# A change to a kernel

A Trainium2 kernel in raw Bass for eight cores. Each change is traced through the code before it is run; then its result is given, and at the end why.

## The inputs

From the reference program:

~~~python
D_MODEL = 1024
BATCH = 8
SEQ = 4096
DEPTH = 2
PLE_DIM = 256
N_MIXERS = 2
N_GLA_LAYERS = (DEPTH + 1) // 2
N_SWA_LAYERS = DEPTH // 2
GLA_HEADS = 4
GLA_DK = D_MODEL // 2 // GLA_HEADS
GLA_DV = D_MODEL // GLA_HEADS
GLA_LOWRANK = 16
GLA_TAU = 16.0
GLA_CHUNK = 64
GLA_IN_COLS = 2 * GLA_HEADS * GLA_DK + 2 * GLA_HEADS * GLA_DV + GLA_LOWRANK
SWA_HEAD_DIM = 64
SWA_Q_HEADS = D_MODEL // SWA_HEAD_DIM
SWA_KV_HEADS = 4
SWA_WINDOW = 128
SWA_BLOCK = 128
SWA_IN_COLS = (SWA_Q_HEADS + 2 * SWA_KV_HEADS) * SWA_HEAD_DIM
D_FF = 4 * D_MODEL
DEEPNORM_ALPHA = (2.0 * DEPTH) ** 0.25
DEEPNORM_BETA = (8.0 * DEPTH) ** -0.25
LN_EPS = 1e-5
RMS_EPS = 1e-5
kernel_name = 'hybrid_gla_swa_sink_deepnorm'
def setup_inputs(seed: int = 0) -> dict:
    key = jax.random.key(seed)
    ks = jax.random.split(key, 22)
    nrm = jax.random.normal
    f32 = jnp.float32
    D = D_MODEL
    x = nrm(ks[0], (BATCH, SEQ, D), f32)
    p = nrm(ks[1], (DEPTH, BATCH, SEQ, PLE_DIM), f32)
    gla_w_in = nrm(ks[2], (N_GLA_LAYERS, D, GLA_IN_COLS), f32) * D ** -0.5
    gla_w_gk_up = nrm(ks[3], (N_GLA_LAYERS, GLA_LOWRANK, GLA_HEADS * GLA_DK), f32) * GLA_LOWRANK ** -0.5
    gla_b_gk = 0.1 * nrm(ks[4], (N_GLA_LAYERS, GLA_HEADS * GLA_DK), f32)
    gla_norm_g = 1.0 + 0.02 * nrm(ks[5], (N_GLA_LAYERS, GLA_DV), f32)
    gla_w_out = nrm(ks[6], (N_GLA_LAYERS, GLA_HEADS * GLA_DV, D), f32) * (GLA_HEADS * GLA_DV) ** -0.5 * DEEPNORM_BETA
    swa_w_qkv = nrm(ks[7], (N_SWA_LAYERS, D, SWA_IN_COLS), f32) * D ** -0.5
    swa_b_qkv = 0.02 * nrm(ks[8], (N_SWA_LAYERS, SWA_IN_COLS), f32)
    swa_sinks = 0.5 * nrm(ks[9], (N_SWA_LAYERS, SWA_Q_HEADS), f32)
    swa_w_out = nrm(ks[10], (N_SWA_LAYERS, SWA_Q_HEADS * SWA_HEAD_DIM, D), f32) * (SWA_Q_HEADS * SWA_HEAD_DIM) ** -0.5 * DEEPNORM_BETA
    swa_b_out = 0.02 * nrm(ks[11], (N_SWA_LAYERS, D), f32)
    mlp_w_up = nrm(ks[12], (DEPTH, D, D_FF), f32) * D ** -0.5
    mlp_w_down = nrm(ks[13], (DEPTH, D_FF, D), f32) * D_FF ** -0.5 * DEEPNORM_BETA
    ln1_g = 1.0 + 0.02 * nrm(ks[14], (DEPTH, D), f32)
    ln1_b = 0.02 * nrm(ks[15], (DEPTH, D), f32)
    ln2_g = 1.0 + 0.02 * nrm(ks[16], (DEPTH, D), f32)
    ln2_b = 0.02 * nrm(ks[17], (DEPTH, D), f32)
    ple_w_proj = nrm(ks[18], (DEPTH, PLE_DIM, D), f32) * PLE_DIM ** -0.5
    ple_w_gate = nrm(ks[19], (DEPTH, D, D), f32) * D ** -0.5
    ple_b_gate = 0.02 * nrm(ks[20], (DEPTH, D), f32)
    return {'x': x, 'p': p,
            'gla_w_in': gla_w_in, 'gla_w_gk_up': gla_w_gk_up, 'gla_b_gk': gla_b_gk,
            'gla_norm_g': gla_norm_g, 'gla_w_out': gla_w_out,
            'swa_w_qkv': swa_w_qkv, 'swa_b_qkv': swa_b_qkv, 'swa_sinks': swa_sinks,
            'swa_w_out': swa_w_out, 'swa_b_out': swa_b_out,
            'mlp_w_up': mlp_w_up, 'mlp_w_down': mlp_w_down,
            'ln1_g': ln1_g, 'ln1_b': ln1_b, 'ln2_g': ln2_g, 'ln2_b': ln2_b,
            'ple_w_proj': ple_w_proj, 'ple_w_gate': ple_w_gate, 'ple_b_gate': ple_b_gate}
~~~

## The kernel

This version passes the check below. Parts that the changes do not touch are left out, as marked.

~~~python
from contextlib import ExitStack
import numpy as np
import concourse.bass as bass
import concourse.mybir as mybir
from concourse.bass_utils import run_bass_kernel_spmd
F32 = mybir.dt.float32
BF16 = mybir.dt.bfloat16
AF = mybir.ActivationFunctionType
ALU = mybir.AluOpType
D = 1024
SEQ = 4096
NB = 8
G = 512
NT = G // 128
NG = SEQ // G
NJ = 2 * NG
UW = 4096
ALPHA = float((2.0 * 2) ** 0.25)
LN_EPS = 1e-5
RMS_EPS = 1e-5
GLA_TAU = 16.0
HALF_LN = -0.6931471805599453
QSCALE = float(128 ** -0.5)
SLOTS = 7
def _fm(W):
    K, M = W.shape
    kc, mc = K // 128, M // 128
    return np.ascontiguousarray(W.reshape(kc, 128, mc, 128).transpose(1, 2, 0, 3)).reshape(128, mc * kc * 128)
def _tm(W, width):
    K, M = W.shape
    kc, nh = K // 128, M // width
    return np.ascontiguousarray(W.reshape(kc, 128, nh, width).transpose(1, 2, 0, 3)).reshape(128, nh * kc * width)
def _hperm():
    cols = []
    for c in range(2):
        for j in range(4):
            for hd in (8 * c + j, 8 * c + 4 + j):
                cols.extend(range(hd * 64, hd * 64 + 64))
    return np.array(cols)
# ... lines 40 to 43 left out
UNITS = (L0_UNITS, L1_UNITS)
NU = L0_N + L1_N
SM_BGK, SM_BQ, SM_BK, SM_SNK, SM_ROW, SM_LNC = 0, 4, 12, 14, 22, 278
SM_W = SM_LNC + 64
# ... lines 48 to 90 left out
def prep_core(x, p):
    T = x.shape[0]
    ng = T // G
    xt = np.ascontiguousarray(x.reshape(ng, G, 8, 128).transpose(0, 3, 2, 1)).reshape(ng, 128, 8 * G)
    pt = np.ascontiguousarray(p.reshape(2, ng, G, 2, 128).transpose(0, 1, 4, 3, 2)).reshape(2, ng, 128, 2 * G)
    return dict(x=np.ascontiguousarray(x), xt=xt, pt=pt)
def layer_of(j):
    return j // NG
def group_of(j):
    return j % NG
def on_act(kind, *key):
    if kind == "up":
        return key[1] % 4 != 3
    if kind == "tr":
        return key[2] % 2 == 1
    if kind == "nrm":
        return key[2] % 2 == 0
    if kind in ("v", "hp"):
        return key[1] % 2 == 0
    return key[1] % 2 == 1
SHARED_UP = 4
HALVED = ("up", "tr", "nrm", "v", "hp", "hc", "ot")
def up_steps(j, m0, m1):
    return [[("up", j, m)] for m in range(m0, m1)]
def down_steps(j):
    out = [[("dn", j, half, uu, t)] for half in range(2) for uu in range(4) for t in range(NT)]
    for t in range(1, NT):
        out[-NT + t].append(("rst", j, 2, t - 1))
    out[-2].append(("nrm", j, 2, 0))
    out[-1].append(("nrm", j, 2, 1))
    return out
def post_steps(j):
    out = [(("rst", j, 2, 3), 0), (("nrm", j, 2, 2), 0), (("nrm", j, 2, 3), 0)]
    for q in range(4):
        out.append((("tr", j, 2, q), 0.5 if q else 4.0))
        out.append((("res", j, 2, q), 0))
    hand = layer_of(j) == 0
    for i in range(2 * NT):
        out.append((("gt", j, i // 2, i % 2), 0.8 if i else 2.0))
        if i:
            out.append((("gb", j, (i - 1) // 2, (i - 1) % 2), 0))
        if hand and i and i % 2 == 0:
            out.append((("hc", j, i // 2 - 1), 0))
        if hand and i > 3 and i % 2 == 0:
            out.append((("hp", j, i // 2 - 2), 0.2))
    out.append((("gb", j, NT - 1, 1), 1.0))
    if j + 1 < NJ:
        out.append((("lp", j + 1), 0))
    if hand:
        out += [(("hc", j, NT - 1), 0), (("hp", j, NT - 2), 0.3), (("hp", j, NT - 1), 2.0)]
    return out
def tail_steps(j, last_half):
    out = last_half
    out += [(("res", j, 1, 0), 0), (("nrm", j, 1, 3), 0), (("res", j, 1, 1), 0)]
    out += [(("tr", j, 1, q), 0.5 if q else 3.0) for q in range(4)]
    out += [(("res", j, 1, 2), 0), (("res", j, 1, 3), 0)]
    return out
def wo_steps(j, t):
    out = [(("wo", j, t, 0), 0.7), (("wo", j, t, 1), 0.7)]
    if t:
        out.insert(1, (("nrm", j, 1, t - 1), 0))
    out.append((("rst", j, 1, t), 0))
    return out
def dense0_steps(j):
    out = [(("gkl", j), 0.6), (("da", j, 0), 0.6), (("da", j, 1), 0)]
    out += [(("v", j, 0, 0), 0.6), (("db", j, 0), 0), (("db", j, 1), 0), (("v", j, 1, 0), 0.6), (("dc", j, 0), 0), (("dc", j, 1), 0)]
    out += [(("v", j, t, 0), 0.6) for t in (2, 3)]
    out += [((k, j, hd), 0.6) for hd in (0, 1) for k in ("q", "k")]
    out += [(("da", j, 2), 0), (("da", j, 3), 0)]
    out += [(("v", j, 0, 1), 0.6), (("db", j, 2), 0), (("db", j, 3), 0), (("v", j, 1, 1), 0.6), (("dc", j, 2), 0), (("dc", j, 3), 0)]
    out += [(("v", j, t, 1), 0.6) for t in (2, 3)]
    out += [((k, j, hd), 0.6) for hd in (2, 3) for k in ("q", "k")]
    out.append((("lh", j), 0))
    late = []
    for half in range(2):
        for t in range(NT):
            out += [(("ra", j, t, half), 0.6)] + late
            late = [(("rb", j, t, half), 0)]
    return out + late
def scan0_steps(j):
    out = [(("kh", j, 0), 0.8), (("ab", j, 0), 0.8), (("kh", j, 1), 0.6), (("ab", j, 1), 0.8)]
    for t in range(NT):
        out += [(("c1", j, t), 1.0), (("c2", j, t), 0), (("sb", j, t), 0)]
        if t:
            proj = wo_steps(j, t - 1)
            out += [(proj[0][0], 1.0)] + proj[1:-2] + [(("og", j, t), 0), (proj[-2][0], 0.3), proj[-1]]
        else:
            out += [(("og", j, t), 0)]
        if t + 2 < NT:
            out += [(("ab", j, t + 2), 1.0), (("kh", j, t + 2), 0.4)]
        out.append((("ot", j, t), 1.2 if t else 2.2))
    last = wo_steps(j, NT - 1)
    last[0] = (last[0][0], 1.5)
    return tail_steps(j, out + last)
def pre1_steps(j):
    out = [(("lh", j), 0)]
    out += [(("q1", j, cc), 1.0) for cc in range(8)]
    out += [(("k1", j, m), 1.0) for m in range(2)]
    out += [(("v1", j, t), 0.8) for t in range(NT)]
    out += [(("bo", j, t), 0) for t in range(NT)]
    nu = 2 * NT
    for u in range(nu + 1):
        if u < nu:
            out.append((("sc", j, u, 0), 1.0))
        if u:
            out += [(("va", j, u - 1), 1.0), (("vb", j, u - 1), 0)]
        if u > 2:
            t, half = (u - 3) // 2, (u - 3) % 2
            out.append((("wo", j, t, half), 0.2))
            if half:
                out.append((("rst", j, 1, t), 0))
            elif t:
                out.append((("nrm", j, 1, t - 1), 0))
        if u:
            out.append((("vc", j, u - 1), 0))
        if u < nu:
            out.append((("sc", j, u, 1), 1.0))
    out.append((("kv", j), 0))
    last = wo_steps(j, NT - 1)
    last[0] = (last[0][0], 1.5)
    return tail_steps(j, out + last)
def woven(main, side, ahead):
    total = sum(gap for _, gap in side)
    rate = (len(main) - ahead) / total if total else 0
    out, at, due = [], 0, 0.0
    for step, gap in side:
        due += gap * rate
        while at < int(due + 1e-6):
            out += main[at]
            at += 1
        out.append(step)
    for m in main[at:]:
        out += m
    return out
def pre_steps(j):
    if layer_of(j):
        return pre1_steps(j)
    dense = dense0_steps(j)
    if j == 2:
        dense = [(step, gap / 4) for step, gap in dense]
    return dense + scan0_steps(j)
def by_group(side):
    out = []
    for step, gap in side:
        if gap or not out:
            out.append([])
        out[-1].append(step)
    return out
def first_jobs():
    out = [("lx", 0), ("lx", 1)] + [s for s, _ in dense0_steps(0)]
    out.insert(out.index(("v", 0, 2, 1)), ("lp", 0))
    out += woven(by_group(dense0_steps(1)), scan0_steps(0), 2)
    out += woven(up_steps(0, 0, 16), scan0_steps(1), 1)
    for k in range(SHARED_UP):
        for group in up_steps(1, 4 * k, 4 * k + 4) + (up_steps(0, 16 + 4 * k, 20 + 4 * k) if k < 4 else []):
            out += group
    for group in down_steps(0):
        out += group
    return out
def whole_order():
    out = first_jobs()
    casts = 0
    for j in range(1, NJ):
        side = [(("lx", j + 1), 0)] + post_steps(j - 1)
        if j + 1 < NJ:
            side += pre_steps(j + 1)
        else:
            side = side[1:]
        main = up_steps(j, 4 * SHARED_UP if j == 1 else 0, 32) + down_steps(j)
        if 2 <= j < 7:
            for at in (4, 16, 28, 40, 52):
                if casts < L1_N:
                    main[at].append(("bg", casts))
                    casts += 1
        out += woven(main, side, 3)
    assert casts == L1_N
    return out + [s for s, _ in post_steps(NJ - 1)]
def unit_of(step):
    kind, j = step[0], step[1] if len(step) > 1 else None
    if j == 1 and (kind in ("v", "q", "k", "ra", "wo") or kind == "up" and step[2] < 4 * SHARED_UP):
        j = 0
    if kind == "up":
        return j, f"up{step[2] // 4}"
    if kind == "dn":
        return j, f"dn{step[2] * 4 + step[3]}"
    if kind == "gt":
        return j, f"gt{step[3]}"
    if kind == "v":
        return j, f"v{step[3]}"
    if kind in ("q", "k"):
        return j, f"{kind}0"
    if kind == "ra":
        return j, f"r{step[3]}"
    if kind == "wo":
        return j, f"wo{step[3]}"
    if kind == "q1":
        return j, f"q{step[2] // 4}"
    if kind in ("k1", "v1"):
        return j, "kv0"
    return None
def block_id(unit):
    j, name = unit
    return UNITS[layer_of(j)][name.rstrip("0123456789")] + int(name.lstrip("abcdefghijklmnopqrstuvwxyz")) + (L0_N if layer_of(j) else 0)
def ring_plan(order):
    first, last = {}, {}
    for i, step in enumerate(order):
        u = unit_of(step)
        if u is not None:
            first.setdefault(u, i)
            last[u] = i
    place, behind = {}, {}
    free = [(-1, s) for s in range(SLOTS)]
    for u in sorted(first, key=first.get):
        at, slot = min(free)
        free.remove((at, slot))
        place[u] = slot
        behind.setdefault(at, []).append(u)
        free.append((last[u], slot))
    return place, behind, first
class Reached:
    def __init__(self):
        self.value = {}
    def __call__(self, name, n):
        if n <= self.value.get(name, 0):
            return False
        self.value[name] = n
        return True
PE_SEMS = ["up", "dn", "tr", "gt", "pj", "hp", "gkl", "da", "v", "q", "k", "ra", "ab", "kh", "c1", "c2", "ot", "wo", "q1", "k1", "v1", "sc", "va"]
DVE_SEMS = ["ini", "up", "dn", "bst", "mv", "nmr", "nrm", "tr", "gt", "pj", "gb", "hc", "hp", "gkl", "db", "v", "q", "k", "rb", "ab", "sf", "og", "ot",
            "wo", "q1", "v1", "sc", "vd", "vc", "car"]
ACT_SEMS = ["ini", "relu", "up", "lnv", "rst", "nrm", "tr", "res", "gt", "hc", "hp", "da1", "da", "dx", "db", "v", "ra", "kh", "ssq", "lns", "c1", "sb", "ot", "k1", "sc", "vl", "vb"]
POOL_SEMS = ["ini", "rm", "res", "dc", "rb", "bo", "sc", "kv"]
def build_nc():
    order = whole_order()
    place, behind, first = ring_plan(order)
    kept = {}
    for i, step in enumerate(order):
        if step[0] in ("v", "q", "k", "ra") and step[1] == 1:
            kept.setdefault(unit_of(step), i)
    store_at = {}
    for u, i in first.items():
        store_at.setdefault(kept.get(u, i), []).append(u)
    seen, fresh = set(), set()
    for u in sorted(first, key=first.get):
        if layer_of(u[0]) == 0 and block_id(u) not in seen:
            seen.add(block_id(u))
            fresh.add(u)
# ... lines 338 to 348 left out
    def stores_before(u):
        return stored[u]
    number, count = {}, {}
    for step in order:
        names = [step]
        if step[0] in HALVED:
# ... lines 355 to 358 left out
    def N(kind, *key):
        return number.get((kind,) + key, 0)
    def evicted(kind, *key):
        if on_act(kind, *key):
            return "act_" + kind, N(kind + "A", *key)
        return "dve_" + kind, N(kind + "D", *key)
    dn_number = {}
    for step in order:
        if step[0] == "dn" and step[3] == 3:
            dn_number[step[1], step[2], step[4]] = len(dn_number) + 1
    def dn_count(j, half, t):
        return dn_number[j, half, t]
    ups = [step for step in order if step[0] == "up"]
    lnr_uses = []
    for step in order:
# ... lines 374 to 379 left out
    x_d = nc.dram_tensor("x", [SEQ, D], F32, kind="ExternalInput").ap()
    xt_d = nc.dram_tensor("xt", [NG, 128, 8 * G], F32, kind="ExternalInput").ap()
    pt_d = nc.dram_tensor("pt", [2, NG, 128, 2 * G], F32, kind="ExternalInput").ap()
    ws_d = nc.dram_tensor("ws", [NU, 128, UW], F32, kind="ExternalInput").ap()
    wpj_d = nc.dram_tensor("wpj", [2, 128, 2048], F32, kind="ExternalInput").ap()
    lnr_d = nc.dram_tensor("lnr", [4, 128, 2 * D], F32, kind="ExternalInput").ap()
    bor_d = nc.dram_tensor("bor", [128, D], F32, kind="ExternalInput").ap()
    wgl_d = nc.dram_tensor("wgl", [128, 256], F32, kind="ExternalInput").ap()
    wgu_d = nc.dram_tensor("wgu", [128, 512], F32, kind="ExternalInput").ap()
    sm_d = nc.dram_tensor("small", [128, SM_W + 256], F32, kind="ExternalInput").ap()
    bgr_d = nc.dram_tensor("bgr", [128, 2 * D], F32, kind="ExternalInput").ap()
    y_d = nc.dram_tensor("y", [SEQ, D], F32, kind="ExternalOutput").ap()
    wsb_d = nc.dram_tensor("wsb", [NU, 128, UW], BF16).ap()
    h1_d = nc.dram_tensor("hmid", [SEQ, D], F32).ap()
    xt1_d = nc.dram_tensor("xtmid", [NG, 128, 8 * G], BF16).ap()
    bos_d = nc.dram_tensor("bos", [128, D], F32).ap()
    st = ExitStack()
    with st:
        def sb(name, shape, dt):
            return st.enter_context(nc.sbuf_tensor(name, shape, dt))
        h_tok = [sb(f"h{c}", [128, NT, D], F32) for c in range(2)]
        xT = [sb(f"xT{c}", [128, 8, G], BF16) for c in range(2)]
        NAR = 32
# ... lines 403 to 420 left out
        mask2 = sb("mask2", [128, 2, 128], BF16)
# ... lines 422 to 433 left out
        ps = [st.enter_context(nc.psum_tensor(f"ps{i}", [128, 512], F32)) for i in range(8)]
        psb = [p_[:].bitcast(BF16) for p_ in ps]
        S = {}
        for e, kinds in (("pe", PE_SEMS), ("dve", DVE_SEMS), ("act", ACT_SEMS), ("pool", POOL_SEMS)):
            for k in kinds:
                S[f"{e}_{k}"] = st.enter_context(nc.semaphore(f"{e}_{k}"))
# ... lines 440 to 442 left out
        for n in dma_names:
            S[n] = st.enter_context(nc.semaphore(n))
        A_Q, A_K, A_V, A_G, A_X, A_KH, A_A, A_OG, A_S, A_P = 0, 4, 8, 16, 24, 24, 28, 30, 16, 8
        def blk(c, i, n=1):
            return ar[c][:, i * 512:(i + n) * 512]
        def xin(c, kc):
            return blk(c, A_X + kc)
        def gate(c, t):
            return blk(c, A_G + 2 * t, 2)
        def p_blk(c, u, kt, hl):
            return blk(c, A_P + (u % 4) * 4 + kt * 2 + hl)
        def heads(ap):
            return ap.rearrange("p (j i) -> p j i", j=4)
        def slot_of(step):
            return ring[place[unit_of(step)]]
        def load_of(step):
            return landed[unit_of(step)]
        def chain(j):
            return j % 2
        def ln_col(j, w):
            return SM_LNC + layer_of(j) * 32 + (w - 1) * 16
        def half_of(i):
            return slice(i * 512, (i + 1) * 512)
        def tile_of(t):
            return slice(t * 128, (t + 1) * 128)
        side = {}
        turn = 0
        for step in order:
# ... lines 471 to 487 left out
        def bank_of(step):
            if step[0] == "up":
                return step[2] % 4
            if step[0] == "dn":
                return step[4]
            return side[step]
        def input_ready(j):
            return ("lx" if layer_of(j) == 0 else "lm") + str(chain(j)), 16 * (group_of(j) // 2 + 1)
        def hid_ready(j, m):
            return (("act_up", N("upA", j, m)), ("dve_up", N("upD", j, m)))
        def rows_ready(j, t):
            return f"lh{chain(j)}{t}", 16 * (j // 2 + 1)
        def normed(j, w):
            return N("trA", j, w, 3), N("trD", j, w, 2)
        last_gt = lambda j: N("gt", j, NT - 1, 1)
        with nc.Block() as block:
            @block.tensor
            def _(pe):
                due = Reached()
                empty = {b: ("dve_ini", 0) for b in range(8)}
                for step in order:
# ... lines 509 to 788 left out
                    elif kind == "sc":
# ... lines 790 to 792 left out
                        if due("dve_q1", N("q1", j, 7)):
                            pe.wait_ge(S["dve_q1"], N("q1", j, 7))
                        if due("act_k1", N("k1", j, 1)):
                            pe.wait_ge(S["act_k1"], N("k1", j, 1))
                        if due("dve_car", 1):
                            pe.wait_ge(S["dve_car"], 1)
                        if due("pool_kv", N("kv", j - 1)):
                            pe.wait_ge(S["pool_kv"], N("kv", j - 1))
                        for hl in range(2):
                            name, n = empty[b0 + hl]
                            if due(name, n):
                                pe.wait_ge(S[name], n)
                        for hl in range(2):
                            pp = slice(hl * 64, hl * 64 + 64)
                            q_ap = heads(blk(c, cp * 4, 4)[pp, :])[:, :, tile_of(t)]
                            ins = pe.matmul(ps[b0 + hl][:], lhsT=kT[pp, cp, tile_of(t + kt)], rhs=q_ap, start=True, stop=True)
                            empty[b0 + hl] = ("act_sc", 2 * N(*step) - 1 + hl)
                        ins.then_inc(S["pe_sc"], 1)
                    elif kind == "va":
                        _, j, u = step
                        c, b0 = chain(j), bank_of(step)
                        t, cp = u // 2, u % 2
                        if due("dve_v1", N("v1", j, t)):
                            pe.wait_ge(S["dve_v1"], N("v1", j, t))
                        if due("dve_sc", N("sc", j, u, 1)):
                            pe.wait_ge(S["dve_sc"], N("sc", j, u, 1))
                        if due("pool_sc", N("sc", j, u, 1)):
                            pe.wait_ge(S["pool_sc"], N("sc", j, u, 1))
                        for b in (b0, b0 + 1):
                            name, n = empty[b]
                            if due(name, n):
                                pe.wait_ge(S[name], n)
                        for kt in range(2):
                            for hl in range(2):
                                vc = cp * 192 + hl * 128
                                pe.matmul(ps[b0][hl * 64:hl * 64 + 64, :], lhsT=v_sb[:, t + kt, vc:vc + 64], rhs=p_blk(c, u, kt, hl), start=(kt == 0), stop=(kt == 1))
                        for kt in range(2):
                            for hl in range(2):
                                vc = cp * 192 + 64
                                ins = pe.matmul(ps[b0 + 1][hl * 64:hl * 64 + 64, :], lhsT=v_sb[:, t + kt, vc:vc + 64], rhs=p_blk(c, u, kt, hl), start=(kt == 0), stop=(kt == 1))
                        empty[b0] = ("dve_vc", N("vc", j, u))
                        empty[b0 + 1] = ("dve_vd", N("va", j, u))
                        ins.then_inc(S["pe_va"], 1)
            @block.vector
            def _(dve):
# ... lines 838 to 844 left out
                dve.wait_ge(S["c_small"], 16)
                dve.tensor_scalar(out=nbgk[:], in0=small[:, SM_BGK:SM_BGK + 4], scalar1=-1.0, scalar2=None, op0=ALU.mult).then_inc(S["dve_ini"], 1)
                xnb_free = {t: ("pe_tr", 0) for t in range(NT)}
                halves = 0
                for step in order:
                    kind = step[0]
                    if kind == "up" and not on_act(*step):
                        _, j, m = step
                        c, b = chain(j), bank_of(step)
                        if due("act_relu", N(*step)):
                            dve.wait_ge(S["act_relu"], N(*step))
                        dve.tensor_tensor(out=blk(c, m), in0=tmpa[m % 2][:], in1=ps[b][:], op=ALU.mult).then_inc(S["dve_up"], 1)
                    elif kind == "dn" and step[3] == 3:
                        _, j, half, uu, t = step
# ... lines 859 to 862 left out
                        if due("pool_res", N("res", j, 1, t)):
                            dve.wait_ge(S["pool_res"], N("res", j, 1, t))
                        dve.scalar_tensor_tensor(out=hs, in0=hs, scalar=ALPHA, in1=ps[b][:], op0=ALU.mult, op1=ALU.add).then_inc(S["dve_dn"], 1)
                        n = dn_count(j, half, t)
                        if due("dve_dn", n):
# ... lines 868 to 874 left out
                    elif kind == "nrm":
                        _, j, w, t = step
                        c = chain(j)
                        if due("act_rst", N("rst", j, w, t)):
                            dve.wait_ge(S["act_rst"], N("rst", j, w, t))
                        dve.tensor_scalar(out=nmr[c][:, t:t + 1], in0=mv[c][:, t, 0:1], scalar1=rstd[c][:, t:t + 1], scalar2=-1.0, op0=ALU.mult, op1=ALU.mult).then_inc(S["dve_nmr"], 1)
                        if not on_act(*step):
                            name, n = xnb_free[t]
                            if due(name, n):
                                dve.wait_ge(S[name], n)
                            dve.tensor_scalar(out=xnb[:, t, :], in0=h_tok[c][:, t, :], scalar1=mv[c][:, t, 0:1], scalar2=rstd[c][:, t:t + 1], op0=ALU.subtract, op1=ALU.mult).then_inc(S["dve_nrm"], 1)
                        xnb_free[t] = ("pe_tr", N("tr", j, w, 3))
                    elif kind == "tr" and not on_act(*step):
# ... lines 888 to 908 left out
                    elif kind == "gb":
# ... lines 910 to 913 left out
                        if due("act_gt", N("gt", j, t, half)):
                            dve.wait_ge(S["act_gt"], N("gt", j, t, half))
                        if due("pe_pj", N(*step)):
                            dve.wait_ge(S["pe_pj"], N(*step))
                        dve.scalar_tensor_tensor(out=sg[:], in0=sg[:], scalar=1.0, in1=ps[b][:], op0=ALU.add, op1=ALU.mult).then_inc(S["dve_pj"], 1)
                        if due("pool_res", N("res", j, 2, t)):
                            dve.wait_ge(S["pool_res"], N("res", j, 2, t))
                        if due("dve_pj", N(*step)):
                            dve.wait_ge(S["dve_pj"], N(*step))
                        dve.scalar_tensor_tensor(out=hs, in0=sg[:], scalar=0.5, in1=hs, op0=ALU.mult, op1=ALU.add).then_inc(S["dve_gb"], 1)
                    elif kind == "hc":
                        _, j, t = step
# ... lines 926 to 944 left out
                    elif kind == "db":
                        _, j, hd = step
                        X, E = fbuf[(hd % 2) * 2], fbuf[(hd % 2) * 2 + 1]
# ... lines 948 to 964 left out
                    elif kind == "k":
                        _, j, hd = step
                        if due("pe_k", N(*step)):
                            dve.wait_ge(S["pe_k"], N(*step))
                        dve.tensor_tensor(out=blk(chain(j), A_K + hd), in0=ps[bank_of(step)][:], in1=fbuf[(hd % 2) * 2][:], op=ALU.mult).then_inc(S["dve_k"], 1)
                    elif kind == "rb":
                        _, j, t, half = step
                        sg = fbuf[(half * NT + t) % 4]
                        if due("act_ra", N("ra", j, t, half)):
                            dve.wait_ge(S["act_ra"], N("ra", j, t, half))
                        dve.scalar_tensor_tensor(out=sg[:], in0=sg[:], scalar=1.0, in1=ps[bank_of(("ra", j, t, half))][:], op0=ALU.add, op1=ALU.mult).then_inc(S["dve_rb"], 1)
                    elif kind == "ab":
                        _, j, t = step
                        if due("pool_ini", 2):
                            dve.wait_ge(S["pool_ini"], 2)
                        if due("pe_ab", N(*step)):
                            dve.wait_ge(S["pe_ab"], N(*step))
                        dve.tensor_tensor(out=heads(blk(chain(j), A_A + t % 2)), in0=heads(ps[bank_of(step)][:]), in1=mask2[:, 1:2, :].broadcast_to([128, 4, 128]), op=ALU.mult).then_inc(S["dve_ab"], 1)
                    elif kind == "c2":
                        _, j, t = step
# ... lines 985 to 987 left out
                        if due("pool_dc", N("dc", j, 3)):
                            dve.wait_ge(S["pool_dc"], N("dc", j, 3))
                        if due("dve_ini", 2):
                            dve.wait_ge(S["dve_ini"], 2)
# ... lines 992 to 1003 left out
                    elif kind == "og":
# ... lines 1005 to 1009 left out
                        if due("pool_rb", N("rb", j, t, 1)):
                            dve.wait_ge(S["pool_rb"], N("rb", j, t, 1))
                        if due("pe_ot", N("ot", j, t) - 1):
                            dve.wait_ge(S["pe_ot"], N("ot", j, t) - 1)
# ... lines 1014 to 1018 left out
                    elif kind == "ot" and not on_act(*step):
                        _, j, t = step
                        c = chain(j)
                        if due("sx" + str(c), 16 * (j // 2)):
                            dve.wait_ge(S["sx" + str(c)], 16 * (j // 2))
                        if due("pe_ot", N(*step)):
                            dve.wait_ge(S["pe_ot"], N(*step))
                        dve.tensor_copy(out=xT[c][:, :, tile_of(t)], in_=psb[bank_of(step)].rearrange("p (k i) -> p k i", k=8)).then_inc(S["dve_ot"], 1)
                    elif kind == "wo":
# ... lines 1028 to 1035 left out
                        if due("pool_bo", N("bo", j, t)):
                            dve.wait_ge(S["pool_bo"], N("bo", j, t))
                        dve.scalar_tensor_tensor(out=hs, in0=hs, scalar=ALPHA, in1=ps[b][:], op0=ALU.mult, op1=ALU.add).then_inc(S["dve_wo"], 1)
                        if due("dve_wo", N(*step)):
                            dve.wait_ge(S["dve_wo"], N(*step))
# ... lines 1041 to 1046 left out
                    elif kind == "q1":
                        _, j, cc = step
                        if due("pe_q1", N(*step)):
                            dve.wait_ge(S["pe_q1"], N(*step))
                        dve.tensor_scalar(out=blk(chain(j), cc), in0=ps[bank_of(step)][:], scalar1=small[:, SM_BQ + cc:SM_BQ + cc + 1], scalar2=0.125, op0=ALU.add, op1=ALU.mult).then_inc(S["dve_q1"], 1)
                    elif kind == "k1" and step == ("k1", NG, 0):
                        if due("act_sb", N("sb", NG - 1, NT - 1)):
                            dve.wait_ge(S["act_sb"], N("sb", NG - 1, NT - 1))
                        if due("pe_c2", N("c2", NG - 1, NT - 1)):
                            dve.wait_ge(S["pe_c2"], N("c2", NG - 1, NT - 1))
                        dve.memset(v_sb, 1.0).then_inc(S["dve_car"], 1)
                        dve.wait_ge(S["dve_car"], 1)
                        for i in (0, 2, 3, 5):
                            dve.memset(v_sb[:, 0, i * 64:(i + 1) * 64], 0.0)
                        dve.memset(kT[:, :, 0:128], 0.0).then_inc(S["dve_car"], 1)
                    elif kind == "v1":
                        _, j, t = step
                        if due("pe_v1", N(*step)):
                            dve.wait_ge(S["pe_v1"], N(*step))
                        if due("dve_car", 2):
                            dve.wait_ge(S["dve_car"], 2)
                        if due("c_rows", 32):
                            dve.wait_ge(S["c_rows"], 32)
                        if due("pool_kv", N("kv", j - 1)):
                            dve.wait_ge(S["pool_kv"], N("kv", j - 1))
                        dve.tensor_tensor(out=v_sb[:, t + 1, :].rearrange("p (c a e) -> p c a e", c=2, a=3)[:, :, 0:3:2, :], in0=ps[bank_of(step)][:, 0:256].rearrange("p (c a e) -> p c a e", c=2, a=2),
                                          in1=small[:, SM_ROW:SM_ROW + 256].rearrange("p (c a e) -> p c a e", c=2, a=2), op=ALU.add).then_inc(S["dve_v1"], 1)
                    elif kind == "sc":
                        _, j, u, kt = step
                        pb = p_blk(chain(j), u, kt, 0)
                        if due("pool_ini", 3):
                            dve.wait_ge(S["pool_ini"], 3)
                        if due("act_sc", 2 * N(*step) - 1):
                            dve.wait_ge(S["act_sc"], 2 * N(*step) - 1)
                        dve.tensor_tensor(out=heads(pb), in0=heads(pb), in1=mask2[:, kt:kt + 1, :].broadcast_to([128, 4, 128]), op=ALU.mult).then_inc(S["dve_sc"], 1)
                    elif kind == "va":
                        _, j, u = step
                        b0, cp, dn = bank_of(step), u % 2, fbuf[(u % 2) * 2]
                        if due("act_ini", 1):
                            dve.wait_ge(S["act_ini"], 1)
                        if due("pe_va", N(*step)):
                            dve.wait_ge(S["pe_va"], N(*step))
                        dve.tensor_tensor(out=heads(dn[:]), in0=heads(ps[b0 + 1][:]), in1=esink[:, cp * 4:(cp + 1) * 4].unsqueeze(2).broadcast_to([128, 4, 128]), op=ALU.add).then_inc(S["dve_vd"], 1)
                    elif kind == "vc":
                        _, j, u = step
                        c, b0, cp, dn = chain(j), bank_of(("va", j, u)), u % 2, fbuf[(u % 2) * 2]
                        if due("act_vb", N("vb", j, u)):
                            dve.wait_ge(S["act_vb"], N("vb", j, u))
                        dve.tensor_tensor(out=xT[c][:, cp * 4:(cp + 1) * 4, tile_of(u // 2)], in0=heads(ps[b0][:]), in1=heads(dn[:]), op=ALU.mult).then_inc(S["dve_vc"], 1)
            @block.scalar
            def _(act):
                due = Reached()
                act.wait_ge(S["c_small"], 16)
                act.activation(out=esink[:], in_=small[:, SM_SNK:SM_SNK + 8], func=AF.Exp).then_inc(S["act_ini"], 1)
                act.wait_ge(S["c_bo"], 16)
                act.mul(out=lnr[:, 1, :], in_=lnr[:, 0, :], mul=1.0 / ALPHA).then_inc(S["act_ini"], 1)
                xnb_free = {t: ("pe_tr", 0) for t in range(NT)}
                for step in order:
                    kind = step[0]
                    if kind == "up":
                        _, j, m = step
                        c, b, i = chain(j), bank_of(step), m % 2
# ... lines 1109 to 1115 left out
                        if on_act(*step):
                            if due("act_relu", N(*step)):
                                act.wait_ge(S["act_relu"], N(*step))
                            act.activation(out=blk(c, m), in_=tmpa[i][:], func=AF.Square).then_inc(S["act_up"], 1)
                    elif kind == "rst":
                        _, j, w, t = step
# ... lines 1122 to 1152 left out
                    elif kind == "res":
                        _, j, w, t = step
                        c = chain(j)
                        if due("dve_nmr", N("nrm", j, w, t)):
                            act.wait_ge(S["dve_nmr"], N("nrm", j, w, t))
                        if not on_act("nrm", j, w, t):
                            if due("dve_nrm", N("nrmD", j, w, t)):
# ... lines 1160 to 1185 left out
                    elif kind == "da":
                        _, j, hd = step
                        X = fbuf[(hd % 2) * 2]
# ... lines 1189 to 1195 left out
                        if hd < 2 and j == 1:
                            if due("pool_rb", N("rb", 0, NT - 1, 1)):
                                act.wait_ge(S["pool_rb"], N("rb", 0, NT - 1, 1))
                        if due("pe_da", N(*step)):
                            act.wait_ge(S["pe_da"], N(*step))
# ... lines 1201 to 1204 left out
                    elif kind == "dc":
                        _, j, hd = step
                        X, E = fbuf[(hd % 2) * 2], fbuf[(hd % 2) * 2 + 1]
# ... lines 1208 to 1305 left out
            def _(pool):
                due = Reached()
                def cast_blocks(units):
                    for u in units:
                        slot = place[u]
                        if u in fresh:
                            pool.dma_start(out=ring[slot][:], in_=ws_d[block_id(u)]).then_inc(S[f"cast{slot}"], 16)
                def rows_next(turn):
                    if turn < len(lnr_uses):
                        if lnr_uses[turn][0] == "bo":
                            pool.dma_start(out=lnr[:, 0, :], in_=bos_d[:, :]).then_inc(S["lnr"], 16)
                        else:
                            _, j, w = lnr_uses[turn]
                            pool.dma_start(out=lnr[:].rearrange("p a d -> p (a d)"), in_=lnr_d[layer_of(j) * 2 + w - 1]).then_inc(S["lnr"], 16)
                pool.dma_start(out=wgl[:].rearrange("p k j -> p (k j)"), in_=wgl_d[:, :]).then_inc(S["c_wgl"], 16)
                pool.dma_start(out=wub[:], in_=wgu_d[:, :]).then_inc(S["c_wub"], 16)
                pool.dma_start(out=blk(0, A_X, 8), in_=xt_d[0]).then_inc(S["lx0"], 16)
                cast_blocks(behind[-1][:3])
                pool.wait_ge(S["dve_ini"], 1)
                pool.affine_select(out=identb[:], in_=identb[:], pattern=[[-1, 128]], compare_op=ALU.is_equal, fill=0.0, base=0, channel_multiplier=1).then_inc(S["pool_ini"], 1)
                pool.affine_select(out=mask2[:, 1, :], in_=mask2[:, 1, :], pattern=[[1, 128]], compare_op=ALU.is_ge, fill=0.0, base=0, channel_multiplier=-1).then_inc(S["pool_ini"], 1)
                pool.affine_select(out=mask2[:, 0, :], in_=mask2[:, 0, :], pattern=[[-1, 128]], compare_op=ALU.is_gt, fill=0.0, base=0, channel_multiplier=1).then_inc(S["pool_ini"], 1)
                cast_blocks(behind[-1][3:6])
                pool.dma_start(out=blk(1, A_X, 8), in_=xt_d[1]).then_inc(S["lx1"], 16)
                cast_blocks(behind[-1][6:])
                pool.wait_ge(S["c_bos"], 16)
                rows_next(0)
                for i, step in enumerate(order):
                    kind = step[0]
                    if kind == "lx" and 2 <= step[1] < NG:
                        _, j = step
                        c = chain(j)
                        if due("pe_dn", N("dn", j - 2, 1, 3, NT - 1)):
                            pool.wait_ge(S["pe_dn"], N("dn", j - 2, 1, 3, NT - 1))
                        pool.dma_start(out=blk(c, A_X, 8), in_=xt_d[group_of(j)]).then_inc(S[f"lx{c}"], 16)
                    elif kind == "bg":
                        _, k = step
# ... lines 1343 to 1351 left out
                    elif kind == "lp":
                        _, j = step
                        layer = layer_of(j)
                        if j:
                            if due("pe_pj", N("gb", j - 1, NT - 1, 1)):
                                pool.wait_ge(S["pe_pj"], N("gb", j - 1, NT - 1, 1))
                            if due("dve_gt", N("gt", j - 1, NT - 1, 1)):
                                pool.wait_ge(S["dve_gt"], N("gt", j - 1, NT - 1, 1))
                        pool.dma_start(out=pT[:].rearrange("p k t -> p (k t)"), in_=pt_d[layer, group_of(j)]).then_inc(S["pT"], 16)
                        if j in (0, NG):
# ... lines 1362 to 1368 left out
                    elif kind == "rb":
# ... lines 1370 to 1375 left out
                        pool.tensor_tensor(out=blk(chain(j), A_G + 2 * t + half).rearrange("p (a e) -> p a e", a=2), in0=sg[:].rearrange("p (a e) -> p a e", a=2),
                                           in1=small[:, SM_ROW:SM_ROW + 256].unsqueeze(1).broadcast_to([128, 2, 256]), op=ALU.mult).then_inc(S["pool_rb"], 1)
                    elif kind == "res":
                        _, j, w, t = step
# ... lines 1380 to 1382 left out
                        if due("act_res", N(*step)):
                            pool.wait_ge(S["act_res"], N(*step))
                        pool.tensor_tensor(out=h_tok[c][:, t, :], in0=h_tok[c][:, t, :], in1=lnr[:, 0, :], op=ALU.mult).then_inc(S["pool_rm"], 1)
                        if due("pool_rm", N(*step)):
                            pool.wait_ge(S["pool_rm"], N(*step))
# ... lines 1388 to 1390 left out
                                pool.wait_ge(S["pool_res"], N(*step))
                            rows_next(turn + 1)
                    elif kind == "bo":
                        _, j, t = step
                        c, turn = chain(j), lnr_turn[("bo", j)]
                        name, n = rows_ready(j, t)
                        if due(name, n):
                            pool.wait_ge(S[name], n)
                        if due("lnr", 16 * (turn + 1)):
                            pool.wait_ge(S["lnr"], 16 * (turn + 1))
                        pool.tensor_tensor(out=h_tok[c][:, t, :], in0=h_tok[c][:, t, :], in1=lnr[:, 0, :], op=ALU.add).then_inc(S["pool_bo"], 1)
                        if t == NT - 1:
                            if due("pool_bo", N(*step)):
                                pool.wait_ge(S["pool_bo"], N(*step))
                            rows_next(turn + 1)
                    elif kind == "sc":
                        _, j, u, kt = step
                        pb = p_blk(chain(j), u, kt, 1)
                        if due("act_sc", 2 * N(*step)):
                            pool.wait_ge(S["act_sc"], 2 * N(*step))
                        pool.tensor_tensor(out=heads(pb), in0=heads(pb), in1=mask2[:, kt:kt + 1, :].broadcast_to([128, 4, 128]), op=ALU.mult).then_inc(S["pool_sc"], 1)
                    elif kind == "kv":
                        _, j = step
                        if due("pe_va", N("va", j, 2 * NT - 1)):
                            pool.wait_ge(S["pe_va"], N("va", j, 2 * NT - 1))
                        pool.tensor_copy(out=kT[:, :, 0:128], in_=kT[:, :, G:G + 128])
                        pool.tensor_copy(out=v_sb[:, 0, :], in_=v_sb[:, NT, :]).then_inc(S["pool_kv"], 1)
                    for u in behind.get(i, ()):
                        if u in fresh:
                            slot = place[u]
                            name = "pe_" + kind
                            if due(name, N(*step)):
                                pool.wait_ge(S[name], N(*step))
                            if due(f"wb{slot}", 16 * stores_before(u)):
                                pool.wait_ge(S[f"wb{slot}"], 16 * stores_before(u))
                            pool.dma_start(out=ring[slot][:], in_=ws_d[block_id(u)]).then_inc(S[f"cast{slot}"], 16)
            @block.sync
            def _(sp):
# ... lines 1429 to 1434 left out
                for i, step in enumerate(order):
                    kind = step[0]
                    if kind == "lx" and step[1] >= NG:
# ... lines 1438 to 1442 left out
                        if due(f"sx{group_of(j) % 2}", n):
                            sp.wait_ge(S[f"sx{group_of(j) % 2}"], n)
                        sp.dma_start(out=blk(c, A_X, 8), in_=xt1_d[group_of(j)]).then_inc(S[f"lm{c}"], 16)
                    elif kind == "lh":
                        _, j = step
                        c, g = chain(j), group_of(j)
                        if j == NG:
                            if due("pool_rb", N("rb", NG - 1, NT - 1, 1)):
                                sp.wait_ge(S["pool_rb"], N("rb", NG - 1, NT - 1, 1))
                            sp.dma_start(out=small[:, SM_ROW:SM_ROW + 256], in_=sm_d[:, SM_ROW:SM_ROW + 256]).then_inc(S["c_rows"], 16)
                        for t in range(NT):
# ... lines 1454 to 1465 left out
                    elif kind == "hp" and step[2] == NT - 1:
# ... lines 1467 to 1470 left out
                        if due("dve_hp", N("hpD", j, 3)):
                            sp.wait_ge(S["dve_hp"], N("hpD", j, 3))
                        sp.dma_start(out=xt1_d[group_of(j)], in_=xT[c][:].rearrange("p k t -> p (k t)")).then_inc(S[f"sx{c}"], 16)
                    for u in store_at.get(i, ()):
                        if u in fresh:
# ... lines 1476 to 1497 left out
                for c in range(2):
                    for t in range(NT):
                        sp.wait_ge(S[f"sh{c}{t}"], 16 * NG)
    return nc
def kernel(**inputs):
    shared = prep_shared(inputs)
    x = np.asarray(inputs["x"], np.float32)
    p = np.asarray(inputs["p"], np.float32)
    nc = build_nc()
    in_maps = []
    for c in range(NB):
        m = dict(shared)
        m.update(prep_core(x[c], p[:, c]))
        in_maps.append(m)
    res = run_bass_kernel_spmd(nc, in_maps, core_ids=list(range(NB)))
    return np.stack([r["y"] for r in res.results], axis=0).astype(np.float32)
~~~

## The check

Each version is built for the chip and then run in the instruction-level simulator with its race detector on. The run must end, and the outputs must be finite and agree with the reference within bounds. A version can fail by a data race, a semaphore race, a deadlock, NaN or inf, wrong values, a read of memory that it has not written, or a refusal by the build. The simulator fills memory that was never written with NaN and refuses most reads of bytes that still belong to an earlier tile.

## Change 1, to the kernel above

~~~diff
--- before.py
+++ after.py
@@ -121,12 +121,13 @@
     return out
 def post_steps(j):
     out = [(("rst", j, 2, 3), 0), (("nrm", j, 2, 2), 0), (("nrm", j, 2, 3), 0)]
-    for q in range(4):
-        out.append((("tr", j, 2, q), 0.5 if q else 4.0))
-        out.append((("res", j, 2, q), 0))
+    out += [(("tr", j, 2, q), 0.6 if q else 4.0) for q in range(4)]
+    out += [(("res", j, 2, 0), 0.4), (("res", j, 2, 1), 0.6), (("res", j, 2, 2), 1.5)]
     hand = layer_of(j) == 0
     for i in range(2 * NT):
-        out.append((("gt", j, i // 2, i % 2), 0.8 if i else 2.0))
+        out.append((("gt", j, i // 2, i % 2), 0.8 if i else 0.6))
+        if i == 1:
+            out.append((("res", j, 2, 3), 0))
         if i:
             out.append((("gb", j, (i - 1) // 2, (i - 1) % 2), 0))
         if hand and i and i % 2 == 0:
@@ -141,14 +142,14 @@
     return out
 def tail_steps(j, last_half):
     out = last_half
-    out += [(("res", j, 1, 0), 0), (("nrm", j, 1, 3), 0), (("res", j, 1, 1), 0)]
+    out.append((("nrm", j, 1, 3), 0))
     out += [(("tr", j, 1, q), 0.5 if q else 3.0) for q in range(4)]
-    out += [(("res", j, 1, 2), 0), (("res", j, 1, 3), 0)]
+    out.append((("res", j, 1, 3), 0))
     return out
 def wo_steps(j, t):
     out = [(("wo", j, t, 0), 0.7), (("wo", j, t, 1), 0.7)]
     if t:
-        out.insert(1, (("nrm", j, 1, t - 1), 0))
+        out[1:1] = [(("nrm", j, 1, t - 1), 0), (("res", j, 1, t - 1), 0)]
     out.append((("rst", j, 1, t), 0))
     return out
 def dense0_steps(j):
@@ -184,14 +185,14 @@
     return tail_steps(j, out + last)
 def pre1_steps(j):
     out = [(("lh", j), 0)]
-    out += [(("q1", j, cc), 1.0) for cc in range(8)]
-    out += [(("k1", j, m), 1.0) for m in range(2)]
-    out += [(("v1", j, t), 0.8) for t in range(NT)]
+    out += [(("q1", j, cc), 0.9) for cc in range(8)]
+    out += [(("k1", j, m), 0.9) for m in range(2)]
+    out += [(("v1", j, t), 0.7) for t in range(NT)]
     out += [(("bo", j, t), 0) for t in range(NT)]
     nu = 2 * NT
     for u in range(nu + 1):
         if u < nu:
-            out.append((("sc", j, u, 0), 1.0))
+            out.append((("sc", j, u, 0), 1.2))
         if u:
             out += [(("va", j, u - 1), 1.0), (("vb", j, u - 1), 0)]
         if u > 2:
@@ -200,11 +201,11 @@
             if half:
                 out.append((("rst", j, 1, t), 0))
             elif t:
-                out.append((("nrm", j, 1, t - 1), 0))
+                out += [(("nrm", j, 1, t - 1), 0), (("res", j, 1, t - 1), 0)]
         if u:
             out.append((("vc", j, u - 1), 0))
         if u < nu:
-            out.append((("sc", j, u, 1), 1.0))
+            out.append((("sc", j, u, 1), 1.1))
     out.append((("kv", j), 0))
     last = wo_steps(j, NT - 1)
     last[0] = (last[0][0], 1.5)
@@ -256,6 +257,7 @@
             side += pre_steps(j + 1)
         else:
             side = side[1:]
+            side, held = side[:-8], side[-8:]
         main = up_steps(j, 4 * SHARED_UP if j == 1 else 0, 32) + down_steps(j)
         if 2 <= j < 7:
             for at in (4, 16, 28, 40, 52):
@@ -264,7 +266,9 @@
                     casts += 1
         out += woven(main, side, 3)
     assert casts == L1_N
-    return out + [s for s, _ in post_steps(NJ - 1)]
+    last = [s for s, _ in post_steps(NJ - 1)]
+    at = last.index(("tr", NJ - 1, 2, 0))
+    return out + last[:at] + [s for s, _ in held] + last[at:]
 def unit_of(step):
     kind, j = step[0], step[1] if len(step) > 1 else None
     if j == 1 and (kind in ("v", "q", "k", "ra", "wo") or kind == "up" and step[2] < 4 * SHARED_UP):
@@ -319,7 +323,7 @@
 DVE_SEMS = ["ini", "up", "dn", "bst", "mv", "nmr", "nrm", "tr", "gt", "pj", "gb", "hc", "hp", "gkl", "db", "v", "q", "k", "rb", "ab", "sf", "og", "ot",
             "wo", "q1", "v1", "sc", "vd", "vc", "car"]
 ACT_SEMS = ["ini", "relu", "up", "lnv", "rst", "nrm", "tr", "res", "gt", "hc", "hp", "da1", "da", "dx", "db", "v", "ra", "kh", "ssq", "lns", "c1", "sb", "ot", "k1", "sc", "vl", "vb"]
-POOL_SEMS = ["ini", "rm", "res", "dc", "rb", "bo", "sc", "kv"]
+POOL_SEMS = ["ini", "rm", "res", "dc", "rb", "bo", "kv"]
 def build_nc():
     order = whole_order()
     place, behind, first = ring_plan(order)
@@ -816,8 +820,6 @@
                             pe.wait_ge(S["dve_v1"], N("v1", j, t))
                         if due("dve_sc", N("sc", j, u, 1)):
                             pe.wait_ge(S["dve_sc"], N("sc", j, u, 1))
-                        if due("pool_sc", N("sc", j, u, 1)):
-                            pe.wait_ge(S["pool_sc"], N("sc", j, u, 1))
                         for b in (b0, b0 + 1):
                             name, n = empty[b]
                             if due(name, n):
@@ -1073,12 +1075,12 @@
                                           in1=small[:, SM_ROW:SM_ROW + 256].rearrange("p (c a e) -> p c a e", c=2, a=2), op=ALU.add).then_inc(S["dve_v1"], 1)
                     elif kind == "sc":
                         _, j, u, kt = step
-                        pb = p_blk(chain(j), u, kt, 0)
+                        pb = blk(chain(j), A_P + (u % 4) * 4 + kt * 2, 2).rearrange("p (a i) -> p a i", a=8)
                         if due("pool_ini", 3):
                             dve.wait_ge(S["pool_ini"], 3)
-                        if due("act_sc", 2 * N(*step) - 1):
-                            dve.wait_ge(S["act_sc"], 2 * N(*step) - 1)
-                        dve.tensor_tensor(out=heads(pb), in0=heads(pb), in1=mask2[:, kt:kt + 1, :].broadcast_to([128, 4, 128]), op=ALU.mult).then_inc(S["dve_sc"], 1)
+                        if due("act_sc", 2 * N(*step)):
+                            dve.wait_ge(S["act_sc"], 2 * N(*step))
+                        dve.tensor_tensor(out=pb, in0=pb, in1=mask2[:, kt:kt + 1, :].broadcast_to([128, 8, 128]), op=ALU.mult).then_inc(S["dve_sc"], 1)
                     elif kind == "va":
                         _, j, u = step
                         b0, cp, dn = bank_of(step), u % 2, fbuf[(u % 2) * 2]
@@ -1403,12 +1405,6 @@
                             if due("pool_bo", N(*step)):
                                 pool.wait_ge(S["pool_bo"], N(*step))
                             rows_next(turn + 1)
-                    elif kind == "sc":
-                        _, j, u, kt = step
-                        pb = p_blk(chain(j), u, kt, 1)
-                        if due("act_sc", 2 * N(*step)):
-                            pool.wait_ge(S["act_sc"], 2 * N(*step))
-                        pool.tensor_tensor(out=heads(pb), in0=heads(pb), in1=mask2[:, kt:kt + 1, :].broadcast_to([128, 4, 128]), op=ALU.mult).then_inc(S["pool_sc"], 1)
                     elif kind == "kv":
                         _, j = step
                         if due("pe_va", N("va", j, 2 * NT - 1)):
~~~

### Trace

**Step 1. The hunks, in order.**
- `post_steps`: the four `tr` steps come first, then `res` 0..2, with `res` 3 after the second `gt`. Touches `h_tok`, `lnr`, and the semaphores `act_res`, `pool_rm`, `pool_res`.
- `tail_steps`: keeps `nrm` 3, the `tr` steps and `res` 3.
- `wo_steps`: `nrm` t-1 and `res` t-1 go in at index 1.
- `pre1_steps`: new gaps, and `res` t-1 after `nrm` t-1.
- `whole_order`: the last 8 side steps of iteration 15 are held and inserted before `tr(15,2,0)`.
- `POOL_SEMS`: `sc` removed.
- PE `va`: the `pool_sc` wait removed.
- DVE `sc`: one multiply over two blocks, waiting for `act_sc` at 2N.
- Pool `sc`: removed.

**Step 2. Is each `res` emitted once, after its `nrm`?**
- `wo_steps(j,0)` is [wo0, wo1, rst]. For t≥1 it is [wo0, nrm, res, wo1, rst].
- `scan0_steps` slices `proj[1:-2]`. That is empty for t-1=0 and [nrm, res] for t-1=1 and 2, giving `res` 0 and 1. `proj[-2]` is still wo1 and `proj[-1]` is still rst. `last = wo_steps(j,3)` gives `res` 2, and the tail gives `res` 3.
- `pre1_steps`, with u from 3 to 8: (u-3)//2 is 0,0,1,1,2,2. The `elif t` branch fires at u=5 (`res` 0) and u=7 (`res` 1). `last` gives 2 and the tail gives 3.
- Post gives 0, 1, 2, then 3 at i=1.

Every list is complete and ascending in t.

**Step 3. Can two users of `lnr` now overlap?** Pool issues `rows_next(turn + 1)` only at the last row of a use, so an interleaving of two uses would deadlock or give wrong rows.
- Order in first_jobs: `res(0,1,*)` sits in scan0(0), woven only with dense0(1), which has no `res` or `bo`. `res(1,1,*)` sits in scan0(1), woven with `up`.
- Each later iteration is post(j-1) followed by pre(j+1). The four `res(j-1,2)` end at i=1 of the post loop, before any `bo` or `res(j+1,1)`.
- In pre1 the four `bo` steps precede u=0, so `bo` 3 issues the next rows before `res` 0 at u=5.

The construction of `lnr_uses` is left out; with uses still contiguous and in the old sequence, their turns do not cross.

**Step 4. Do the readers of `res` still come later?** DVE `dn` waits for `pool_res` N("res", j, 1, t). Those steps are in the side list before group j's down steps. `gb` (t,half) waits for `pool_res` N("res", j, 2, t). `gb` (0,0) comes after `res` 3 in the list at i=1, and the others come later still. All waits point back in the common order, so this makes no cycle.

**Step 5. Does an early `res` overwrite `h_tok` before `nrm` reads it?**
- Odd t: DVE reads `h_tok` into `xnb`, and ACT `res` checks `dve_nrm` under `if not on_act`.
- Even t: ACT itself does the `nrm` read, then the `res` write. The rest of that branch is left out. The Trainium skill's PSUM page calls the ScalarE queue strict FIFO, and the read of one row precedes a write of the same row issued after it. That states queue order, not a completion fence, so a small doubt stays for `res(j,1,2)`, now straight after `nrm(j,1,2)`.
- `nmr[c][:, t]` is next written at `nrm(j,2,t)`. That follows `dn`, which waits for `pool_res`, and Pool waited for `act_res`. The next overwrite is therefore ordered.
- `wo` t works on row t while `res` works on row t-1, so the rows are disjoint.

**Step 6. The held steps.** post_steps(14) has layer 1, so `hand` is false and `lp` 15 is present. Counting gt by i, its last eight are gt5, gb4, gt6, gb5, gt7, gb6, gb7, lp(15). They stay in that order. They follow main 15 and rst/nrm of (15,2), and precede `tr(15,2,0)`.
- `pT`: `lp` 15 waits for the last `gb` of 14 by `pe_pj`, and precedes `gb(15,...)`. Readers and writer keep their order.
- `xT`: the held `gt` reads chain 0, while `tr(15,2)` writes chain 1.
- Banks: `side` covers only steps other than up and dn. Their sequence, gt/gb of 14 then `tr` of 15, is what it was, so a rotation over these steps yields the same banks. The assignment lines are left out.
- Could `xnb` be overwritten? `nrm(15,2,*)` writes after `tr(14,2)`, which remains in the early part. No conflict.

**Step 7. Does the longer life of the gate weights exhaust the ring?** Units (14,gt0) and (14,gt1) now live past the down steps of 15. Main 15 uses one up or dn unit at a time and no pre steps run, so about three of `SLOTS = 7` are live. `min(free)` finds a slot whose last use is already past. For layer 0 the pre gaps are unchanged, because the moved `res` steps carry gap 0. The post gaps shift only the weaving; `woven` still leaves the last 3 main groups after all side steps, so `tr(j+1,1,*)` still precedes `nrm(j,2,0)` in `out[-2]`.

**Step 8. The merged mask multiply.**
- `blk(c, 8 + (u%4)*4 + kt*2, 2)` at u=0, kt=0 is blocks 8 and 9; at u=2, kt=1 it is 18 and 19; at u=7, kt=1 it is 22 and 23. `p_blk` places hl=0 and hl=1 on exactly those two adjacent blocks.
- 1024 columns become [128, 8, 128]. The mask is broadcast from [128,1,128] to the same shape, as it was with 4. All operands are BF16 in SBUF or broadcast views, in place with an identical pattern, so the instruction is legal for VectorE.
- Does it wait for both halves? PE records `2 * N(*step) - 1 + hl`, so hl=1 is count 2N, and DVE waits for `act_sc` 2N. At the first step N=1 it waits for 2. Both exponentials are covered.

**Step 9. What goes with the removed Pool block?** Its wait was `act_sc`; its increment `pool_sc` served the PE wait that is also gone.
- `va` waits for `dve_sc` N("sc", j, u, 1). DVE does one increment per sc step, and kt=0 comes before kt=1 in its count, so PE sees all 16 heads' worth.
- Pool `kv` still waits for `pe_va` of the last unit. PE had already waited for `act_k1` and `dve_v1`, so Pool's read of `kT` and `v_sb` is ordered through PE. Pool `res` has its own `act_res` wait.
- Could a left-out line still use `pool_sc`? ACT's `sc` is not printed. Its overwrite hazard runs against `pe_va` of u-4, which follows the DVE multiply anyway. No printed line uses the name.

**Step 10. New order in layer 1.** At u=5 the order is wo(1,0), nrm 0, res 0, vc(4). ACT does `vb` before `res`, and DVE `vc` waits only for `act_vb`; ACT `res` waits for `dve_nmr`, which DVE does before `vc`. No cycle arises.

**Step 11. Weighing.** No step reached a failure. The riskiest new access is the DVE multiply over the block that Pool used to mask. It closes by `dve.wait_ge(S["act_sc"], 2 * N(*step))` ahead of it and by the `dve_sc` wait in `va` behind it. The residue is the close pair of `nrm` and `res` on ACT. The forecast is a pass.

Verdict before the run: it passes the check (chance of passing: 87 in 100).

### Result

The version failed with a data race.

~~~text
RaceCondition: Single-core race (core 0)
WRITE(xT1) without proper synchronization with prior op READ(xT1) that updates sx1 to 64, but this WRITE only waited on sx1 >= 48. The prior op is SDMA packets on HWDGE queue of SP (qSPDynamicHW) engines 0,1,2,3,4,5,6,7,8,9,10,11,12,13,14,15 (#294 on engine 0).
Prior Instruction I-31060 :  SP DMACopy out=[dt.bfloat16@xtmid_set+3670016:[[4096, 128], [1, 4096]]] in=[dt.bfloat16@xT1_set:[[4096, 128], [1, 4096]]] queue=qSPDynamicHW mode=Copy oob_is_err=True cce_op=AluOpType.bypass single_packet=False ant_dge_precooked=True  update:S[sx1]+=16
Current Instruction I-21534 : DVE TensorTensor out=[dt.bfloat16@xT1_set:[[4096, 128], [512, 4], [1, 128]]] in=[dt.float32@ps6_set:[[512, 128], [1, 512]], dt.float32@fbuf0_set:[[512, 128], [1, 512]]] op=AluOpType.mult  update:S[dve_vc]++1
~~~

## Trying a fix

The read is SP's store of `xT[1]` at `hp(7, 3)`: offset 3670016 is 7 × 128 × 4096, the fourth store on `sx1`, hence 64. The write is DVE `vc(9, 0)`; its 48 comes from `ot` of group 7, 16 * (7 // 2). Formerly Pool `bo` waited for `lh`, loads SP issued after that store; within each ring their writes follow its reads. Pool `sc`, the `pool_sc` wait in `va` and `pe_va` carried this order to `vc`. Removing that `pool_sc` wait cut the path: DVE first waits for `pool_bo` at `wo`, after `vc(9, 0)`. Chain 0 keeps cover through `c_rows` 32. The repair must finish all layer 0 stores before `vc` writes. Waiting there serves both chains and keeps the merged multiply.

~~~diff
--- before.py
+++ after.py
@@ -1093,4 +1093,6 @@
                         _, j, u = step
                         c, b0, cp, dn = chain(j), bank_of(("va", j, u)), u % 2, fbuf[(u % 2) * 2]
+                        if due("sx" + str(c), 8 * NG):
+                            dve.wait_ge(S["sx" + str(c)], 8 * NG)
                         if due("act_vb", N("vb", j, u)):
                             dve.wait_ge(S["act_vb"], N("vb", j, u))
~~~

Each chain stores four layer 0 groups, so `8 * NG` is 64, exactly the final count of `sx0` and `sx1`. The wait precedes the first `vc` write on either chain. The stores of groups 6 and 7 come from post steps that precede `pre_steps(8)` and `pre_steps(9)`, so no cycle should arise. Another order that ran silently through Pool `sc`, or an untested effect of the moved `res` and held steps, may still show; most printed paths have their own waits. Chance of passing: 82 in 100.

The patched version passed the check.

The pass confirms that waiting for the full count of `sx1` ahead of the first layer 1 `vc` on chain 1 closes the race; a chip was not tried. It cures the fault and keeps the merged multiply. On chain 0 the same wait only repeats an order that `c_rows` 32 already gave. The repair did not have to finish all layer 0 stores: a `vc` needs only the store reads of its own chain to be done, and the patch waits for its own chain's count alone. That count also waits for the store's write to land, which the hazard does not need. That SP issues the `lh` loads on the store's queue, over the same engines, is inferred, because the body of that loop is left out. The moved `res` and held steps passed along with it, but no run tested them alone.

## Why change 1 failed

The rule comes from the Trainium skill's DMA page: a DMA has finished when its full semaphore count has arrived. A completed later DMA on the same queue shows that an earlier one has finished reading, but only on the engines that both used. Before the change the `lh` loads gave that proof and Pool `sc` passed it on. By that rule nothing holds a chip's write back in the failing version either, so the copy stored in `xtmid` could be corrupted; this was not run.

The trace in hindsight. Step 9 failed. "Its wait was `act_sc`; its increment `pool_sc` served the PE wait that is also gone" listed the block's own wait only, though Pool reaches `sc` after the `bo` waits on `lh` and `lnr`. The step looked at the waits of Pool `kv` and Pool `res`, never at what `vc` overwrites. Step 10 named `vc`, said "DVE `vc` waits only for `act_vb`", and tested that for a cycle, not for readers of `xT[c]`. The printed `hp` store and the printed `ot` wait together show the gap.

Step 9's "all 16 heads' worth" is wrong: a unit is one `cp`, two blocks of four heads for each `kt`, so 8 heads. Step 7's "about three" live slots holds: two gate units and one up or dn unit. Step 5's ACT doubt was not what the message reported, and the patched version passed with that pair of steps unchanged.

To carry over. When a block on one engine is removed with its increment, list every earlier wait on that engine which the increment carried onward. Then check each later read or write that the increment ordered, directly or through other engines, against the DMA and engine accesses that those waits covered.
